# A change to a kernel

A Trainium2 kernel in Tile. Each change is traced through the code before it is run; then its result is given, and at the end why.

## The inputs

From the reference program:

~~~python
D_MODEL = 1024
BATCH = 1
SEQ = 512
DEPTH = 1
HGRN_KDIM = 128
HGRN_VDIM = 128
HGRN_HEADS = D_MODEL // HGRN_KDIM
HGRN_WIDTH = HGRN_HEADS * HGRN_KDIM
GLA_CHUNK = 64
SG_CHUNK = 128
SG_GROUP_CH = 128
SG_GROUPS = D_MODEL // SG_GROUP_CH
SG_WIDTH = SG_GROUPS * SG_GROUP_CH
IN_SPLITS = (HGRN_WIDTH, HGRN_WIDTH, HGRN_WIDTH, HGRN_WIDTH, HGRN_WIDTH,
             SG_WIDTH, SG_WIDTH, SG_WIDTH, D_MODEL, D_MODEL)
IN_WIDTH = 5 * HGRN_WIDTH + 3 * SG_WIDTH + 2 * D_MODEL
RMS_EPS = 1e-6
LN_EPS = 1e-5
LB_FLOOR = 1e-20
CHUNK = 64
MIX_WIDTH = D_MODEL
POOL_WIDTH = MIX_WIDTH // 2
POOL_WINDOWS = (2, 4, 8, 16)
POOL_GROUP = POOL_WIDTH // len(POOL_WINDOWS)
ATTN_HEADS = 8
HEAD_DIM = (MIX_WIDTH - POOL_WIDTH) // ATTN_HEADS
ATTN_WIDTH = ATTN_HEADS * HEAD_DIM
IDX_HEADS = 8
IDX_DIM = 64
TOPK_MAX = 256
Q_BLOCK = 128
ROPE_THETA = 10000.0
MEM_TOKENS = 256
MEM_HEADS = 4
MEM_HEAD_DIM = 128
MEM_WIDTH = MEM_HEADS * MEM_HEAD_DIM
N_GROUPS = 4
EXPERTS_PER_GROUP = 8
def setup_inputs(seed=0):
    out = dict(first_inputs(seed))
    for name, value in second_inputs(seed + 1).items():
        if name != "x":
            out[name + "_2"] = value
    return out
def setup_inputs(seed=0):
    import zlib
    import numpy as np
    out = dict(_drawn_inputs(seed))
    spreads = {}
    factors = {'ln_b': 3.783,
     'q_norm_2': 5.612,
     'k_norm_2': 4.76,
     'idx_k_norm_2': 3.475,
     'xattn_norm_2': 5.247,
     'mem_norm_2': 4.311,
     'xattn_q_norm_2': 5.267,
     'xattn_k_norm_2': 7.776,
     'router_group_b_2': 19.16,
     'router_expert_b_2': 35.247,
     'ffn_norm_2': 8.0}
    for name, (base, spread) in spreads.items():
        noise = np.random.default_rng([zlib.crc32(name.encode()), seed]).standard_normal(out[name].shape)
        drawn = base * np.exp(spread * noise) if base else spread * noise
        out[name] = __import__('jax').numpy.asarray(drawn.astype(out[name].dtype))
    for name, factor in factors.items():
        out[name] = (out[name] * factor).astype(out[name].dtype)
    return out
~~~

## The kernel

This version passes the check below. Parts that the changes do not touch are left out, as marked.

~~~python
import concourse.bass as bass
import concourse.tile as tile
from concourse import mybir
F32 = mybir.dt.float32
F32R = mybir.dt.float32r
BF = mybir.dt.bfloat16
I32 = mybir.dt.int32
U8 = mybir.dt.uint8
AF = mybir.ActivationFunctionType
OP = mybir.AluOpType
AX = mybir.AxisListType
PSUM = bass.MemoryType.PSUM
DRAM = bass.MemoryType.DRAM
S = 512
D = 1024
NEG = -3.0e38
GONE = -3.3e38
NOTOK = 1024.0
def host_consts():
    import numpy as np
    c = {}
    p = np.arange(128)
# ... lines 23 to 42 left out
def ap_of(t, off, dims):
    return bass.AP(tensor=t.tensor, offset=t.offset + off, ap=[t.ap[0]] + [list(d) for d in dims])
def body(tc, I, out, dbg=None, upto=99):
    with tc.tile_pool(name="sb", bufs=1) as sb, tc.tile_pool(name="ps", bufs=2, space=PSUM) as ps, \
            tc.tile_pool(name="dr", bufs=1, space=DRAM) as dr:
        program(tc, I, out, sb, ps, dr, dbg, upto)
def program(tc, I, out, sb, ps, dr, dbg, upto):
    nc = tc.nc
    def dump(name, ap):
        if dbg is not None and name in dbg:
            nc.sync.dma_start(dbg[name], ap)
    def c1(shape, name, dt=F32):
        return sb.tile(shape, dt, name=name)
    def a16(name, dt=F32, shape=(128, 8, 512)):
        return sb.tile(list(shape), dt, name=name, tag="a16", bufs=6)
    def w2(name, shape=(128, 512), dt=F32, bufs=4):
        return sb.tile(list(shape), dt, name=name, tag="s2", bufs=bufs)
    def s4(name, shape=(128, 2, 512), dt=F32):
        return sb.tile(list(shape), dt, name=name, tag="s4", bufs=8)
    def row_bc(ap1, n, name, tag="s4", bufs=8, q=None):
        t = sb.tile([128, n], F32, name=name, tag=tag, bufs=bufs)
        (q or nc.scalar).dma_start(t, bass.AP(tensor=ap1.tensor, offset=ap1.offset, ap=[[0, 128], [1, n]]))
        return t
    def col(ap1, k, name, tag=None, q=None):
        t = sb.tile([128, k], F32, name=name, tag=tag or name, bufs=6 if tag else 1)
        (q or nc.scalar).dma_start(t, bass.AP(tensor=ap1.tensor, offset=ap1.offset, ap=[[1, 128], [128, k]]))
        return t
    mhalf = c1([128, 32], "mhalf")
# ... lines 71 to 74 left out
    def load_x(i):
        xt = s4(f"x{i}", (128, D))
        nc.sync.dma_start(xt, I["x"][0, i * 128:(i + 1) * 128, :])
        xts.append(xt)
    for i in range(2):
        load_x(i)
        if i == 0:
            nw = row_bc(I["norm_w"], D, "nw", q=nc.sync)
            csq = c1([128, 3, 128], "csq")
            nc.sync.dma_start(csq, I["c_sq"])
    ident, adm, iota = csq[:, 0, :], csq[:, 1, :], csq[:, 2, :]
    pend = []
    def flush(keep=0):
        while len(pend) > keep:
            pend.pop(0)()
    def rstd_of(ss, n, k, eps, name):
        r = sb.tile([128, k], F32, name=name, tag="rstd", bufs=6)
        nc.gpsimd.tensor_scalar(r, ss, 1.0 / n, eps, OP.mult, OP.add)
        nc.gpsimd.tensor_tensor(r, r, mhalf[:, :k], OP.pow)
        return r
    def split(src, hi, lo, gain=None, eng=None):
        if gain is None:
            nc.scalar.activation(hi, src, AF.Copy)
            (eng or nc.vector).tensor_tensor(lo, src, hi.bitcast(F32), OP.subtract)
        else:
            nc.scalar.activation(hi, src, AF.Copy, scale=gain)
            nc.vector.scalar_tensor_tensor(lo, src, gain, hi.bitcast(F32), OP.mult, OP.subtract)
    def load_w(src, c0, n, name, kb=8, dst=None, eng=None):
        ncol = src.shape[1]
        if dst is None:
            w = sb.tile([128, 2, kb, n], F32R, name=name, tag="w16", bufs=2)
            dst = (w[:, 0], w[:, 1])
        hi, lo = dst
        k2 = kb // 2
        for b in range(2):
            raw = sb.tile([128, k2, n], F32, name=f"{name}_r{b}", tag="wr", bufs=2)
            nc.sync.dma_start(raw, bass.AP(tensor=src.tensor, offset=src.offset + c0 + b * k2 * 128 * ncol,
                                           ap=[[ncol, 128], [128 * ncol, k2], [1, n]]))
            split(raw, hi[:, b * k2:(b + 1) * k2], lo[:, b * k2:(b + 1) * k2], eng=eng)
        return hi, lo
    def mm3(o, ah, al, bh, bl, first=True, last=True):
        nc.tensor.matmul(o, ah, bh, start=first, stop=False)
        nc.tensor.matmul(o, ah, bl, start=False, stop=False)
        nc.tensor.matmul(o, al, bh, start=False, stop=last)
    def pmm(name):
        return ps.tile([128, 512], F32, name=name, tag="mm", bufs=3)
    def psm(name):
        return ps.tile([128, 512], F32, name=name, tag="sm", bufs=3)
    def ptp(name):
        return ps.tile([128, 512], F32, name=name, tag="tp", bufs=2)
    def proj_T(o, w, c0, act, kb=8, m=128):
        for k in range(kb):
            mm3(o, w[0][:, k, c0:c0 + m], w[1][:, k, c0:c0 + m], act[0][:, k, :], act[1][:, k, :],
                k == 0, k == kb - 1)
    def proj_tok(o, act, i, w, c0, n, ks, kw=None, first=True, last=True):
        kw = ks if kw is None else kw
        for j, (k, k2) in enumerate(zip(ks, kw)):
            mm3(o, act[0][:, k, i * 128:(i + 1) * 128], act[1][:, k, i * 128:(i + 1) * 128],
                w[0][:, k2, c0:c0 + n], w[1][:, k2, c0:c0 + n],
                first and j == 0, last and j == len(ks) - 1)
    def to_T(src, i, dst, nk=8):
        for k0 in range(0, nk, 4):
            p = ptp(f"tp_{dst[0].tensor.name}_{i}_{k0}")
            for k in range(4):
                nc.tensor.transpose(p[:, k * 128:(k + 1) * 128], src[:, (k0 + k) * 128:(k0 + k + 1) * 128], ident)
            pv = p.rearrange("p (k t) -> p k t", k=4)
            split(pv, dst[0][:, k0:k0 + 4, i * 128:(i + 1) * 128], dst[1][:, k0:k0 + 4, i * 128:(i + 1) * 128])
    def sumsq(src, name):
        scr = w2(name + "_s", (128, D), BF)
        ss = sb.tile([128, 1], F32, name=name + "_q", tag="ss", bufs=4)
        nc.scalar.activation(scr, src, AF.Square, accum_out=ss)
        return ss
    def norm_tile(dst, src, wb, name, eps=1e-6):
        r = rstd_of(sumsq(src, name), D, 1, eps, name + "_r")
        nc.vector.scalar_tensor_tensor(dst, src, r, wb, OP.mult, OP.mult)
    def e8(name, shape, dt=F32):
        return sb.tile(list(shape), dt, name=name, tag="e8", bufs=3)
# ... lines 152 to 176 left out
    cmask = sb.tile([128, 6, 64], U8, name="cmask", tag="cm", bufs=1)
# ... lines 178 to 181 left out
    V = a16("V", F32, (128, 4, 1024))
    y = V
    st = {}
    def gla_proj(h):
        hp, j = divmod(h, 2)
        c0 = h * 128
        if j == 0:
# ... lines 189 to 198 left out
            for jj in range(2):
                G = a16(f"G{h + jj}", F32, (128, 8, 512))
                T = e8(f"T{h + jj}", (128, 2048))
# ... lines 202 to 215 left out
            for jj in range(2):
# ... lines 217 to 221 left out
                nc.vector.scalar_tensor_tensor(q, p, float(128 ** -0.5), s, OP.mult, OP.mult)
    def gla_gate(hp):
        wg = load_w(w_in, 4 * D + hp * 256, 256, f"wga{hp}")
        gate = s4(f"gate{hp}", (128, 4, 256))
        for ip in range(2):
            p = pmm(f"pg{hp}_{ip}")
            for ii in range(2):
                proj_tok(p[:, ii * 256:(ii + 1) * 256], hT, 2 * ip + ii, wg, 0, 256, range(8))
            gv = gate[:, 2 * ip:2 * ip + 2, :]
            pv = p.rearrange("p (i c) -> p i c", i=2)
            nc.scalar.activation(gv, pv, AF.Sigmoid)
            nc.vector.tensor_tensor(gv, gv, pv, OP.mult)
        st["gate", hp] = gate
    def gla_scores(h):
# ... lines 236 to 249 left out
        def blocks(kt, qt, name, other=0):
            p = psm(name)
            for c in range(4):
                for j in range(2):
                    k0, q0 = c * 128 + j * 64, c * 128 + (j ^ other) * 64
                    nc.tensor.matmul(p[64 * j:64 * j + 64, c * 64:c * 64 + 64], kt[:, k0:k0 + 64], qt[:, q0:q0 + 64],
                                     start=True, stop=True)
            return p[:, 0:256].rearrange("p (c t) -> p c t", c=4)
        def put(src, other, copy):
            for j in range(2):
                js = slice(64 * j, 64 * j + 64)
                copy(ap_of(G[js], 2048 + (j ^ other) * 64, [[128, 4], [1, 64]]), src[js])
# ... lines 262 to 264 left out
        B = w2(f"B{h}", (128, 4, 64))
        nc.scalar.activation(B, pl, AF.Copy)
        def widen(m):
            nb = 256 // m
            a, sa = toff[m]
            nc.vector.tensor_tensor(
                ap_of(G, 0, [[512, 2], [2 * m, nb], [1, m]]), ap_of(G, 0, [[512, 2], [2 * m, nb], [1, m]]),
                ap_of(T, a + 1, [[sa, 2], [2, nb], [0, m]]), OP.mult)
            nc.vector.tensor_tensor(
                ap_of(G, 1024 + m, [[512, 2], [2 * m, nb], [1, m]]),
                ap_of(G, 1024 + m, [[512, 2], [2 * m, nb], [1, m]]),
                ap_of(T, a + sa, [[-sa, 2], [2, nb], [0, m]]), OP.mult)
# ... lines 277 to 313 left out
    def gla_out(h):
        G, T, q = st[h]
        hp, j = divmod(h, 2)
        sm = st["sm", h]
        gate = st["gate", hp]
        po = psm(f"po{h}")
# ... lines 320 to 328 left out
        ss = sb.tile([128, 4], F32, name=f"oss{h}", tag="ss4", bufs=2)
# ... lines 330 to 336 left out
    def sg_input():
# ... lines 338 to 349 left out
        for i in range(4):
            bst = sb.tile([128, 2, 6], F32, name=f"bst{i}", tag="bst", bufs=2)
# ... lines 352 to 390 left out
    wsT = sb.tile([128, 8, 128], F32, name="wsT", tag="s4", bufs=8)
# ... lines 392 to 420 left out
    yd = dr.tile([2 * S, D], F32, name="yd")
# ... lines 422 to 424 left out
    SC = float(128 ** -0.5)
# ... lines 426 to 431 left out
        pend.append(lambda i=i, xt=xt: to_T(xt, i, (mmT[:, 0], mmT[:, 1])))
# ... lines 433 to 436 left out
    ctok = sb.tile([128, 4], F32, name="ctok", tag="rstd", bufs=6)
    nc.scalar.dma_start(ctok, I["c_tok"])
    rbf = sb.tile([128, 3, 128], BF, name="rbf", tag="cm", bufs=1)
# ... lines 440 to 448 left out
    vm = kvm[:, 1].rearrange("p (i c) -> p i c", i=2)
    def head_norm(p, name, nh, hd):
        t = s4(name)
        nc.scalar.activation(t[:, 0, :], p, AF.Square)
        ss = sb.tile([128, nh], F32, name=name + "_q", tag="ss8", bufs=4)
        nc.vector.tensor_reduce(ss, t[:, 0, :].rearrange("p (h v) -> p h v", h=nh), AX.X, OP.add)
        r = rstd_of(ss, hd, nh, 1e-6, name + "_r")
        nc.vector.tensor_tensor(t[:, 1, :].rearrange("p (h v) -> p h v", h=nh),
                                p.rearrange("p (h v) -> p h v", h=nh), ap_of(r, 0, [[1, nh], [0, hd]]), OP.mult)
        return t
# ... lines 459 to 468 left out
        def turn():
            tp = ptp(f"tkm{c}")
            for h in range(2):
                for i in range(2):
                    nc.tensor.transpose(tp[:, h * 256 + i * 128:h * 256 + i * 128 + 128],
                                        kn[:, i * 256 + h * 128:i * 256 + h * 128 + 128], ident)
            nc.scalar.activation(kmT[:, 2 * c:2 * c + 2, :], tp.rearrange("p (h m) -> p h m", h=2), AF.Copy,
                                 scale=gq[:, 0:1])
# ... lines 477 to 498 left out
    def load_w4(src, name, eng=None):
        ws = [load_w(src, c * 256, 256, f"{name}{c}", eng=eng) for c in range(2)]
        hi, lo = a16(name + "_H", F32R), a16(name + "_L", F32R)
        for c in range(2):
            ws.append(load_w(src, 512 + c * 256, 256, f"{name}{2 + c}",
                             dst=(hi[:, :, c * 256:(c + 1) * 256], lo[:, :, c * 256:(c + 1) * 256]), eng=eng))
        return ws
    def residual(i, c, n, p, xt):
        nc.vector.tensor_tensor(xt[:, c * n:(c + 1) * n], p, xt[:, c * n:(c + 1) * n], OP.add)
    x1d = dr.tile([S, D], F32, name="x1d")
    x2d = dr.tile([S, D], F32, name="x2d")
# ... lines 510 to 518 left out
        def normed(ii):
            i = 2 * ip + ii
            norm_tile(xt[ii], xt[ii], fw, f"nf_{i}")
            nc.sync.dma_start(x1d[i * 128:(i + 1) * 128, :], xt[ii])
            norm_tile(xt[ii], xt[ii], nw, f"n2_{i}")
            pend.append(lambda i=i, x=xt[ii]: to_T(x, i, h2T))
# ... lines 525 to 550 left out
    def rope_gain(ap1, name, t):
        g = row_bc(ap1, 64, name + "_g", tag="s2", bufs=4)
        nc.vector.tensor_tensor(t[:, 0], rope[:, 0], ap_of(g, 0, [[0, 4], [1, 64]]), OP.mult)
        nc.vector.tensor_tensor(t[:, 1, :, 0:32], rope[:, 1, :, 0:32], ap_of(g, 32, [[0, 4], [1, 32]]), OP.mult)
        nc.vector.tensor_tensor(t[:, 1, :, 32:64], rope[:, 1, :, 32:64], ap_of(g, 0, [[0, 4], [1, 32]]), OP.mult)
# ... lines 556 to 578 left out
    sc1 = sb.tile([128, 256], F32, name="sc1", tag="sc1", bufs=1)
    scs = [None, sc1, ksc[:, 1024:1408], ksc[:, 1408:1920]]
    def load_qk(off, c, name):
        return load_w(w_in2, off + c * 256, 256, f"w{name}{c}")
    def qk_unit(w, c, ip, name, tab, norm, put):
        p = pmm(f"p{name}{c}_{ip}")
        for ii in range(2):
            proj_tok(p[:, ii * 256:(ii + 1) * 256], h2T, 2 * ip + ii, w, 0, 256, range(8))
        if norm:
            x = head_norm(p, f"{name}n{c}_{ip}", 8, 64)
        else:
            x = s4(f"{name}x{c}_{ip}")
            nc.scalar.activation(x[:, 1, :], p, AF.Copy)
        ro = rotate(x, tab, 2 * ip, 2, 4, f"{name}o{c}_{ip}", None)
        def turn():
            tp = ptp(f"t{name}{c}_{ip}")
            for pp in range(2):
                for ii in range(2):
                    nc.tensor.transpose(tp[:, pp * 256 + ii * 128:pp * 256 + ii * 128 + 128],
                                        ro[:, ii * 256 + pp * 128:ii * 256 + pp * 128 + 128], ident)
            put(tp.rearrange("p (a t) -> p a t", a=2), c, ip)
        pend.append(turn)
    def put_qi(tp, c, ip):
        nc.scalar.activation(qiT[:, 2 * c:2 * c + 2, ip * 256:(ip + 1) * 256], tp, AF.Copy)
    def put_k(tp, c, ip):
        nc.scalar.activation(kT[:, 2 * c:2 * c + 2, ip * 256:(ip + 1) * 256], tp, AF.Copy)
    def put_q(tp, c, ip):
        nc.scalar.activation(qT[:, 2 * c:2 * c + 2, ip * 256:(ip + 1) * 256], tp, AF.Copy)
# ... lines 607 to 609 left out
    turns = pend[2:]
# ... lines 611 to 631 left out
    kss = sb.tile([128, 4], F32, name="kss", tag="ss8", bufs=4)
# ... lines 633 to 637 left out
    def turn_kz():
        tp = ptp("tkz")
        for i in range(4):
            nc.tensor.transpose(tp[:, i * 128:(i + 1) * 128], kz[:, i].rearrange("p a c -> p (a c)"), ident)
        nc.scalar.activation(kiT, tp, AF.Copy)
    pend.append(turn_kz)
    bias = [adm] + [None] * 3
    def score(i):
        n = 128 * (i + 1)
        acc = scs[i]
        for h in range(8):
            p = psm(f"ps{i}_{h}")
            hs = slice(64 * (h % 2), 64 * (h % 2) + 64)
            nc.tensor.matmul(p[:, :n], qiT[hs, h // 2, i * 128:(i + 1) * 128], kiT[hs, :n], start=True, stop=True)
            rl = w2(f"rl{i}_{h}")
            nc.scalar.activation(rl[:, :n], p[:, :n], AF.Relu)
            if h == 0:
                nc.vector.tensor_scalar(acc, rl[:, :n], wi[:, i, 0:1], 0.0, OP.mult, OP.add)
            else:
                nc.vector.scalar_tensor_tensor(acc, rl[:, :n], wi[:, i, h:h + 1], acc, OP.mult, OP.add)
        nc.vector.tensor_tensor(acc[:, n - 128:n], acc[:, n - 128:n], adm, OP.add)
        bias[i] = acc
    def topk(i):
        acc = bias[i]
        for rd in range(16):
            m8 = sb.tile([128, 8], F32, name=f"m8_{i}_{rd}", tag="m8", bufs=6)
            nc.vector.max(m8, acc)
            nc.vector.match_replace(acc, m8, acc, NEG)
        nc.vector.tensor_scalar(acc, acc, NEG, -1e30, OP.is_gt, OP.mult)
    wk = load_qk(1024, 0, "k")
    qk_unit(wk, 0, 0, "k", rk, True, put_k)
    flush(1)
    score(1)
    qk_unit(wk, 0, 1, "k", rk, True, put_k)
    flush(1)
    score(2)
    wk = load_qk(1024, 1, "k")
    for ip in range(2):
        qk_unit(wk, 1, ip, "k", rk, True, put_k)
        flush(1)
    score(3)
    pcat = a16("pcat", F32R, (128, 2, 4, 512))
    cnt = c1([128, 4, 16], "cnt")
    nc.sync.dma_start(cnt, bass.AP(tensor=I["c_cnt"].tensor, offset=0, ap=[[0, 128], [16, 4], [1, 16]]))
    psc = col(I["pool_scale_2"], 4, "psc", q=nc.sync)
    pw = w2("pw", (128, 4, 128))
    nc.scalar.dma_start(pw, I["pool_w_2"][0].rearrange("g c d -> c g d"))
    pool_in = []
    def pool_unit(c):
        w = load_w(w_in2, c * 256, 256, f"wpu{c}", eng=nc.gpsimd)
        for j in range(2):
            g = 2 * c + j
            p = pmm(f"ppu{g}")
            proj_T(p, w, j * 128, h2T)
            ub = s4(f"pool{g}")
            cs, mx, win = ub[:, 0, :], ub[:, 1, :], 2 << g
            u = w2(f"poolu{g}")
            nc.scalar.activation(u, p, AF.Copy)
            nc.vector.tensor_tensor_scan(cs, u, u, 0.0, OP.add, OP.bypass)
            nc.gpsimd.tensor_tensor(mx[:, win:], cs[:, win:], cs[:, :512 - win], OP.subtract)
            nc.gpsimd.tensor_tensor(mx[:, :win], cs[:, :win], cnt[:, g, :win], OP.mult)
            nc.gpsimd.tensor_tensor(mx[:, :win], mx[:, :win], u[:, :win], OP.subtract)
            nc.vector.scalar_tensor_tensor(mx[:, win:], mx[:, win:], 1.0 / win, u[:, win:], OP.mult, OP.subtract)
            pool_in.append(mx)
            yield
    def pool_out(g):
        pp_ = psm(f"ppm{g}")
        nc.tensor.matmul(pp_, pw[:, g, :], pool_in[g], start=True, stop=True)
        split(pp_, pcat[:, 0, g, :], pcat[:, 1, g, :], psc[:, g:g + 1])
# ... lines 707 to 712 left out
    def v_unit(c, ip):
        p = pmm(f"pvv{c}_{ip}")
        for ii in range(2):
            proj_tok(p[:, ii * 256:(ii + 1) * 256], h2T, 2 * ip + ii, wv2[c], 0, 256, range(8))
        nc.scalar.activation(v[:, 2 * ip:2 * ip + 2, c * 256:(c + 1) * 256],
                             p.rearrange("p (i c) -> p i c", i=2), AF.Copy)
# ... lines 719 to 723 left out
    acat = a16("acat", F32R, (128, 2, 4, 512))
    def attend(i):
        n = 128 * (i + 1)
        po = []
        for pr in range(4):
            pm_ = s4(f"pm{i}_{pr}")
            mx = sb.tile([128, 8], F32, name=f"mx{i}_{pr}", tag="mx8", bufs=6)
            for hh in range(2):
                h = 2 * pr + hh
                p = psm(f"pS{i}_{h}")
                hs = slice(64 * hh, 64 * hh + 64)
                nc.tensor.matmul(p[:, :n], qT[hs, pr, i * 128:(i + 1) * 128], kT[hs, pr, :n], start=True, stop=True)
                nc.vector.tensor_tensor_reduce(out=pm_[:, hh, :n], in0=p[:, :n], in1=bias[i][:, :n], scale=1.0,
                                               scalar=NEG, op0=OP.add, op1=OP.max, accum_out=mx[:, hh:hh + 1])
            nc.scalar.activation(mx[:, 2:4], mx[:, 0:2], AF.Copy, scale=-0.125)
            for hh in range(2):
                nc.scalar.activation(pm_[:, hh, :n], pm_[:, hh, :n], AF.Exp, bias=mx[:, 2 + hh:3 + hh], scale=0.125,
                                     accum_out=mx[:, 4 + hh:5 + hh])
            nc.vector.reciprocal(mx[:, 6:8], mx[:, 4:6])
            for hh in range(2):
                nc.scalar.activation(pm_[:, hh, :n], pm_[:, hh, :n], AF.Copy, scale=mx[:, 6 + hh:7 + hh])
            def gather(pr=pr, pm_=pm_):
                if pr == 0:
                    po.append(pmm(f"pat{i}"))
                pt = s4(f"PT{i}_{pr}")
                for hh in range(2):
                    tp = ptp(f"tP{i}_{pr}_{hh}")
                    for j in range(i + 1):
                        nc.tensor.transpose(tp[:, j * 128:(j + 1) * 128], pm_[:, hh, j * 128:(j + 1) * 128], ident)
                    if hh:
                        nc.scalar.activation(pt[:, hh, :n], tp[:, :n], AF.Copy)
                    else:
                        nc.vector.tensor_copy(pt[:, hh, :n], tp[:, :n])
                for j in range(i + 1):
                    for hh in range(2):
                        h = 2 * pr + hh
                        nc.tensor.matmul(po[0][64 * hh:64 * hh + 64, pr * 128:(pr + 1) * 128],
                                         v[:, j, h * 64:(h + 1) * 64], pt[:, hh, j * 128:(j + 1) * 128],
                                         start=j == 0, stop=j == i)
                if pr == 3:
                    split(po[0].rearrange("p (a t) -> p a t", a=4), acat[:, 0, :, i * 128:(i + 1) * 128],
                          acat[:, 1, :, i * 128:(i + 1) * 128])
            pend.append(gather)
            yield
    def fill_first():
        for c in range(2):
            v_unit(c, 1)
            yield
        for c in range(2):
            yield from pool_unit(c)
            if c == 0:
                topk(3)
        for g in range(4):
            pool_out(g)
        yield
    fill = fill_first()
    for i in range(2):
        for _ in attend(i):
            next(fill, None)
            flush(2)
        if i == 0:
            topk(2)
    for _ in fill:
        pass
    wrt = w2("wrt", (128, 8, 40))
    nc.gpsimd.memset(wrt[:, :, 4:8], 0.0)
# ... lines 790 to 802 left out
    def mix_out(ip):
        xt = [s4(f"xs{2 * ip + ii}", (128, D)) for ii in range(2)]
        for ii in range(2):
            i = 2 * ip + ii
            nc.sync.dma_start(xt[ii], x1d[i * 128:(i + 1) * 128, :])
        def part(p, i, c):
            proj_tok(p, (pcat[:, 0], pcat[:, 1]), i, wo2[c], 0, 256, range(4), last=False)
            proj_tok(p, (acat[:, 0], acat[:, 1]), i, wo2[c], 0, 256, range(4), range(4, 8), first=False)
        def normed(ii):
            i = 2 * ip + ii
            nc.sync.dma_start(x2d[i * 128:(i + 1) * 128, :], xt[ii])
            h = s4(f"h3_{i}", (128, D))
            norm_tile(h, xt[ii], nwx, f"n3_{i}")
            turns.append(lambda i=i, x=h: to_T(x, i, h3T))
        if ip == 0:
            for c in range(4):
                p = pmm(f"pwo2{c}_{ip}")
                for ii in range(2):
                    part(p[:, ii * 256:(ii + 1) * 256], 2 * ip + ii, c)
                for ii in range(2):
                    residual(2 * ip + ii, c, 256, p[:, ii * 256:(ii + 1) * 256], xt[ii])
                yield
            for ii in range(2):
                normed(ii)
        else:
            for ii in range(2):
                for c2 in range(2):
                    p = pmm(f"pwo2{c2}_{ip}_{ii}")
                    for c in range(2):
                        part(p[:, c * 256:(c + 1) * 256], 2 * ip + ii, 2 * c2 + c)
                    residual(2 * ip + ii, c2, 512, p, xt[ii])
                    yield
                normed(ii)
    turns = []
    fill = mix_out(0)
    for i in range(2, 4):
        for k, _ in enumerate(attend(i)):
            flush(2)
            if k % 2 or i == 3:
                next(fill, None)
    flush()
    for _ in fill:
        pass
    h3T = (a16("h3T_h", F32R), a16("h3T_l", F32R))
    for _ in mix_out(1):
        pass
    for f in turns[:2]:
        f()
    pend.extend(turns[2:])
    if dbg is not None and "x2" in dbg:
        nc.sync.dma_start(dbg["x2"], x2d.rearrange("(i p) d -> p i d", p=128))
    if upto <= 2:
        return
# ... lines 856 to 858 left out
    def load_gu(e, name, tag="a16", steps=False):
        gu = sb.tile([128, 2, 8, 256], F32, name=f"gu{name}", tag=tag, bufs=6 if tag == "a16" else 2)
        if name in ("0", "1"):
            fetch = [lambda c=c, w=w: nc.sync.dma_start(gu[:, c], w[e].rearrange("(k p) f -> p k f", p=128))
                     for c, w in enumerate((wge, wue))]
        else:
            fetch = [lambda c=c, w=w: nc.sync.dma_start(gu[:, c].rearrange("p k f -> p (k f)"),
                                                        w[e].rearrange("(p k) f -> p (k f)", p=128))
                     for c, w in enumerate((wge, wue))]
        if steps:
            return gu, fetch
        for f in fetch:
            f()
        return gu
    def load_dn(es, name, tag, steps=False):
        if tag == "wr":
            dn = [sb.tile([128, D], F32, name=f"dn{name}_{f}", tag="wr", bufs=2) for f in range(2)]
# ... lines 876 to 878 left out
        else:
            t = sb.tile([128, len(es), 2, D], F32, name=f"dn{name}", tag=tag, bufs=3 if tag == "e8" else 2)
# ... lines 881 to 889 left out
    PLACES = ((("a16", "a16"), ("e8", "e8")), (("a16", "a16"), ("w16",)), (("a16", "w16"), ("e8", "wr")))
    gus = [load_gu(e, str(e)) for e in range(4)]
    qm = e8("qm", (128, 4, 512))
    wxq = [load_w(I["xattn_wq_2"][0], c * 256, 256, f"wxq{c}") for c in range(2)]
    def xq_unit(c, ip):
        p = pmm(f"pxq{c}_{ip}")
        for ii in range(2):
            proj_tok(p[:, ii * 256:(ii + 1) * 256], h3T, 2 * ip + ii, wxq[c], 0, 256, range(8))
        qn = head_norm(p, f"xqn{c}_{ip}", 4, 128)[:, 1, :]
        def turn():
            tp = ptp(f"txq{c}_{ip}")
            for h in range(2):
                for ii in range(2):
                    nc.tensor.transpose(tp[:, h * 256 + ii * 128:h * 256 + ii * 128 + 128],
                                        qn[:, ii * 256 + h * 128:ii * 256 + h * 128 + 128], ident)
            nc.scalar.activation(qm[:, 2 * c:2 * c + 2, ip * 256:(ip + 1) * 256],
                                 tp.rearrange("p (a t) -> p a t", a=2), AF.Copy)
        pend.append(turn)
    for c in range(2):
        xq_unit(c, 0)
    turns = pend[2:]
    del pend[2:]
    flush()
    pend.extend(turns)
    for c in range(2):
        xq_unit(c, 1)
        flush(2)
    wxo = [load_w(I["xattn_wo_2"][0], c * 512, 512, f"wxo{c}", kb=4) for c in range(2)]
    fx = a16("fx", F32, (128, 4, D))
    nc.sync.dma_start(fx, x2d.rearrange("(i p) d -> p i d", p=128))
    gus.append(load_gu(4, "4"))
    oT = {}
    def xatt(i):
        po = []
        for hp in range(2):
            p = psm(f"pxs{i}_{hp}")
            for hh in range(2):
                h = 2 * hp + hh
                nc.tensor.matmul(p[:, hh * 256:(hh + 1) * 256], qm[:, h, i * 128:(i + 1) * 128], kmT[:, h, :],
                                 start=True, stop=True)
            mx = sb.tile([128, 8], F32, name=f"xmx{i}_{hp}", tag="mx8", bufs=6)
            nc.vector.tensor_reduce(mx[:, 0:2], p.rearrange("p (h m) -> p h m", h=2), AX.X, OP.max)
            nc.vector.tensor_scalar(mx[:, 2:4], mx[:, 0:2], -1.0, None, OP.mult)
            pept = s4(f"xpe{i}_{hp}")
            pe, pt = pept[:, 0, :], pept[:, 1, :]
            for hh in range(2):
                nc.scalar.activation(pe[:, hh * 256:(hh + 1) * 256], p[:, hh * 256:(hh + 1) * 256], AF.Exp,
                                     bias=mx[:, 2 + hh:3 + hh], accum_out=mx[:, 4 + hh:5 + hh])
            nc.vector.reciprocal(mx[:, 6:8], mx[:, 4:6])
            for hh in range(2):
                nc.vector.tensor_scalar(pe[:, hh * 256:(hh + 1) * 256], pe[:, hh * 256:(hh + 1) * 256],
                                        mx[:, 6 + hh:7 + hh], None, OP.mult)
            def gather(hp=hp, pe=pe, pt=pt):
                if hp == 0:
                    po.append(pmm(f"pxo{i}"))
                tp = ptp(f"txp{i}_{hp}")
                for a in range(4):
                    nc.tensor.transpose(tp[:, a * 128:(a + 1) * 128], pe[:, a * 128:(a + 1) * 128], ident)
                nc.vector.tensor_copy(pt, tp)
                for hh in range(2):
                    h = 2 * hp + hh
                    for a in range(2):
                        nc.tensor.matmul(po[0][:, h * 128:(h + 1) * 128], vm[:, a, h * 128:(h + 1) * 128],
                                         pt[:, hh * 256 + a * 128:hh * 256 + a * 128 + 128],
                                         start=a == 0, stop=a == 1)
                if hp == 1:
                    o2 = s4(f"oT{i}", (128, 2, 4, 128), F32R)
                    oT[i] = (o2[:, 0], o2[:, 1])
                    split(po[0].rearrange("p (a t) -> p a t", a=4), o2[:, 0], o2[:, 1])
            pend.append(gather)
            yield
    CAP = 64
    x3d = dr.tile([S, D], F32, name="x3d")
    rs = c1([128, 4], "rs")
    rb = e8("rb", (128, 2048))
    rbo = [0]
    def carve(*shape):
        n = 1
        for x in shape:
            n *= x
        o, rbo[0] = rbo[0], rbo[0] + n
        assert rbo[0] <= 2048
        dims, step = [], n
        for x in shape:
            step //= x
            dims.append([step, x])
        return ap_of(rb, o, dims)
    lg = carve(4, 40)
    def cross_out(i):
        xt = fx[:, i, :]
        scr = w2(f"n4_{i}_s", (128, 512), BF)
        ss = sb.tile([128, 2], F32, name=f"n4_{i}_q", tag="ss", bufs=4)
        for c in range(2):
            p = pmm(f"pwx{c}_{i}")
            for k in range(4):
                mm3(p, oT[i][0][:, k, :], oT[i][1][:, k, :], wxo[c][0][:, k, :], wxo[c][1][:, k, :], k == 0, k == 3)
            residual(i, c, 512, p, xt)
            nc.scalar.activation(scr, xt[:, c * 512:(c + 1) * 512], AF.Square, accum_out=ss[:, c:c + 1])
        nc.gpsimd.tensor_tensor(ss[:, 0:1], ss[:, 0:1], ss[:, 1:2], OP.add)
        r = rs[:, i:i + 1]
        nc.gpsimd.tensor_scalar(r, ss[:, 0:1], 1.0 / D, 1e-6, OP.mult, OP.add)
        nc.gpsimd.tensor_tensor(r, r, mhalf[:, :1], OP.pow)
        nc.sync.dma_start(x3d[i * 128:(i + 1) * 128, :], xt)
        def logits():
            xT = s4(f"x3T{i}", (128, 8, 128))
            for k0 in range(0, 8, 4):
                p = ptp(f"tph4_{i}_{k0}")
                for k in range(4):
                    nc.tensor.transpose(p[:, k * 128:(k + 1) * 128], ap_of(xt, k0 + k, [[8, 128]]), ident)
                pv = p.rearrange("p (k t) -> p k t", k=4)
                if k0:
                    nc.scalar.activation(xT[:, 4:8, :], pv, AF.Copy)
                else:
                    nc.vector.tensor_copy(xT[:, 0:4, :], pv)
            p = psm(f"prt{i}")
            for k in range(8):
                nc.tensor.matmul(p[:, :40], xT[:, k, :], wrt[:, k, :], start=k == 0, stop=k == 7)
            nc.vector.scalar_tensor_tensor(lg[:, i, :], p[:, :40], r, brb, OP.mult, OP.add)
        return logits
    V_ = nc.vector
    R2 = sb.tile([128, 2, 4, 2, 32], F32, name="R2", tag="sc1", bufs=1)
# ... lines 1011 to 1014 left out
    def route(i):
        def top(src, k, b, name):
            m8 = sb.tile([128, 8], F32, name=f"{name}8_{i}", tag="m8", bufs=6)
            V_.max(m8, src)
            V_.tensor_copy(best[:, i, b, 0:k], m8[:, 0:k])
            rest = carve(src.shape[-1])
            V_.match_replace(rest, best[:, i, b, :], src, GONE)
            return rest
# ... lines 1023 to 1056 left out
    def count(i):
        for i2 in range(i + 1):
            nc.tensor.matmul(cnts[:, i * 32:(i + 1) * 32], trib if i2 == i else oneb, mh[:, i2, :],
                             start=i2 == 0, stop=i2 == i)
        vv = carve(2)
        V_.scalar_tensor_tensor(vv, cnts[:, i * 32:i * 32 + 2], 1.0, mh[:, i, 0:2], OP.add, OP.mult)
        V_.tensor_tensor(sel[:, i], ap_of(iota, 1, [[0, 2], [1, 64]]), ap_of(vv, 0, [[1, 2], [0, 64]]), OP.is_equal)
    def place(i):
        Cn = carve(2, 32)
        V_.tensor_tensor(Cn, ohs[:, :, i, :], ap_of(cnts, i * 32, [[0, 2], [1, 32]]), OP.mult)
        V_.tensor_reduce(pos[:, i, :], Cn, AX.X, OP.add)
        V_.tensor_tensor(am[:, i], ap_of(iota, 0, [[0, 2], [1, 64]]), ap_of(pos, i * 2, [[1, 2], [0, 64]]), OP.is_equal)
    def lists_of(p, i, src):
        for j in range(2):
            for par in range(2):
                nc.tensor.matmul(p[64 * par:64 * par + 64, 0:16], am[:, i, j, :],
                                 ap_of(src[:, j, i, :], par, [[2, 16]]),
                                 start=j == 0 and i == 0, stop=j == 1 and i == 3)
    for i in range(4):
        for _ in xatt(i):
            flush(3)
        if i > 1:
            pend.append(cross_out(i - 2))
    flush()
    pend.append(cross_out(2))
    flush()
    lgs = cross_out(3)
    for i in range(3):
# ... lines 1085 to 1088 left out
    lgs()
    if dbg is not None and "x3" in dbg:
        nc.sync.dma_start(dbg["x3"], fx)
    if upto <= 3:
        return
    gates = route(3)
    rows0 = [pmm(f"rows0_{half}") for half in range(2)]
    def rows_of(i):
        for k in range(8):
            nc.tensor.matmul(rows0[k // 4][:, (k % 4) * 128:(k % 4 + 1) * 128], fx[:, i, k * 128:(k + 1) * 128],
                             sel[:, i].rearrange("p e s -> p (e s)"), start=i == 0 and k % 4 == 0,
                             stop=i == 3 and k % 4 == 3)
# ... lines 1101 to 1111 left out
    def tokens(p, n, name):
        src = sb.tile([128, n], I32, name=name + "_i", tag=name[:2] + "_i")
        V_.tensor_scalar(src, p, NOTOK, None, OP.add)
        e = sb.tile([128, n], F32, name=name + "_e", tag=name[:2] + "_e")
        V_.tensor_scalar(e, p, NOTOK, None, OP.add)
        return src, e
    def places(p, n):
        row, rowf = c1([128, n], "row", I32), c1([128, n], "rowf")
        V_.tensor_scalar(row, p, NOTOK, None, OP.add)
        V_.tensor_scalar(rowf, p, NOTOK, None, OP.add)
        src, e = c1([128, n], "srci", I32), c1([128, n], "srcf")
        V_.tensor_scalar(e, rowf, float(S), -float(S), OP.is_ge, OP.mult)
        V_.tensor_tensor(e, e, rowf, OP.add)
        V_.tensor_copy(src, e)
        return row, src, e
# ... lines 1127 to 1129 left out
    def fetch_rows(h, sidx):
        nc.gpsimd.indirect_dma_start(out=h, out_offset=None, in_=x3d,
                                     in_offset=bass.IndirectOffsetOnAxis(ap=sidx, axis=0),
                                     bounds_check=S - 1, oob_is_err=False)
    def turn_rows(h, name):
        for k0 in range(0, 8, 4):
            tp = ptp(f"thg{name}_{k0}")
            for k in range(4):
                nc.tensor.transpose(tp[:, k * 128:(k + 1) * 128], ap_of(h, k0 + k, [[8, 128]]), ident)
            yield tp
    def expert_up(rows, r, gate, ws, name, between=None):
        m = 128 // len(ws)
        hT_ = s4(f"hgT{name}", (128, 8, 128))
        for k0, tp in zip((0, 4), rows):
            V_.tensor_tensor(hT_[:, k0:k0 + 4, :], tp.rearrange("p (k t) -> p k t", k=4),
                             ap_of(fcol0 if name == "0" else fcol, k0, [[1, 4], [0, 128]]), OP.mult)
        pg = pmm(f"pgu{name}")
        for k in range(8):
            if between and k == 2:
                between()
            for a, (gu, _) in enumerate(ws):
                nc.tensor.matmul(pg[m * a:m * a + m, :], hT_[:, k, m * a:m * a + m],
                                 ap_of(gu, k * 256, [[2048, 2], [1, 256]]), start=k == 0, stop=k == 7)
        sh = w2(f"sh{name}")
        sa = sh[:, 0:256]
        nc.scalar.activation(sa, pg[:, 0:256], AF.Silu, scale=r)
        V_.scalar_tensor_tensor(sa, sa, gate, pg[:, 256:512], OP.mult, OP.mult)
        return sh
    def expert_down(sh, ws, src, name, last=False, row=None):
        m = 128 // len(ws)
        sa, hd = sh[:, 0:256], sh[:, 256:512].rearrange("p (f t) -> p f t", f=2)
        tp = ptp(f"thd{name}")
        for f in range(2):
            nc.tensor.transpose(tp[:, f * 128:(f + 1) * 128], ap_of(sa, f, [[2, 128]]), ident)
        nc.scalar.activation(hd, tp[:, :256].rearrange("p (f t) -> p f t", f=2), AF.Copy)
        if row is not None:
            yr = s4(f"yr{name}", (128, D))
            for half in range(2):
                hs = slice(half * 512, half * 512 + 512)
                po = psm(f"pdn{name}_{half}")
                for f in range(2):
                    for a, (gu, dn) in enumerate(ws):
                        nc.tensor.matmul(po[m * a:m * a + m, :], hd[:, f, m * a:m * a + m], dn[f][:, hs],
                                         start=f == 0, stop=f == 1)
                if half:
                    V_.tensor_copy(yr[:, hs], po)
                else:
                    nc.scalar.activation(yr[:, hs], po, AF.Copy)
            nc.gpsimd.indirect_dma_start(out=yd, out_offset=bass.IndirectOffsetOnAxis(ap=row, axis=0), in_=yr,
                                         in_offset=None, bounds_check=2 * S - 1, oob_is_err=False)
            return None
        yh, yl = s4(f"yh{name}", (128, D), F32R), s4(f"yl{name}", (128, D), F32R)
        put = []
        def down(half):
            hs = slice(half * 512, half * 512 + 512)
            po = psm(f"pdn{name}_{half}")
            for f in range(2):
                for a, (gu, dn) in enumerate(ws):
                    nc.tensor.matmul(po[m * a:m * a + m, :], hd[:, f, m * a:m * a + m], dn[f][:, hs],
                                     start=f == 0, stop=f == 1)
            split(po, yh[:, hs], yl[:, hs])
        def where():
            put.append(w2(f"put{name}", dt=F32R))
            for i in range(4):
                V_.tensor_scalar(put[0][:, i * 128:(i + 1) * 128], iota, float(128 * i), src, OP.add, OP.is_equal)
        def add(i, half):
            p = (pmm if half else psm)(f"pad{name}_{i}_{half}")
            hs = slice(half * 512, half * 512 + 512)
            pi = put[0][:, i * 128:(i + 1) * 128]
            nc.tensor.matmul(p, pi, yh[:, hs], start=True, stop=False)
            nc.tensor.matmul(p, pi, yl[:, hs], start=False, stop=True)
            V_.tensor_tensor(fx[:, i, hs], fx[:, i, hs], p, OP.add)
        def add_rows():
            where()
            for i in range(4):
                for half in range(2):
                    add(i, half)
        if last:
            where()
            for half in range(2):
                down(half)
            results()
            for half in range(2):
                hs = slice(half * 512, half * 512 + 512)
                for i in range(4):
                    add(i, half)
                    nc.sync.dma_start(out[0, i * 128:(i + 1) * 128, hs], fx[:, i, hs])
            return None
        for half in range(2):
            down(half)
        return add_rows
    row, srci, srcf = places(plist[:, 0:16], 16)
    def results():
        ys = [sb.tile([128, 4, D], F32, name=f"yt{j}", tag=tag, bufs=n)
              for j, (tag, n) in enumerate((("w16", 2), ("a16", 6)))]
        for i in range(4):
            for j in range(2):
                t = ys[j][:, i, :]
                nc.sync.dma_start(t, yd[j * S + i * 128:j * S + (i + 1) * 128, :])
            nc.gpsimd.tensor_tensor(ys[0][:, i, :], ys[0][:, i, :], ys[1][:, i, :], OP.add)
        for i in range(4):
            V_.tensor_tensor(fx[:, i, :], fx[:, i, :], ys[0][:, i, :], OP.add)
    for r in range(1, 4):
        fetch_rows(hg[r % 3], srci[:, r:r + 1])
# ... lines 1234 to 1236 left out
    def other_lists():
        for c in range(2):
            p = psm(f"pgl{c}")
            for i in range(4):
                lists_of(p, i, R2[:, :, :, c, :])
            V_.tensor_copy(grs[:, c, :], p[:, 0:16])
        pall = psm("pall")
        for i in range(4):
            nc.tensor.matmul(pall[:, 0:32], oneb, mh[:, i, :], start=i == 0, stop=i == 3)
        V_.tensor_reduce(nmx, pall[:, 0:32], AX.X, OP.max)
        V_.tensor_copy(nmi, nmx)
    add_rows = None
    ONEHOT = (2, 5, 8, 11, 14, 15)
    for r in range(16):
        es, (gtags, dtags), last = (2 * r, 2 * r + 1), PLACES[r % 3], r == 15
        gu, fetch = [], []
        for e, tag in zip(es, gtags):
            if e < len(gus):
                gu.append(gus[e])
            else:
                t, f = load_gu(e, str(e), tag, True)
                gu.append(t)
                fetch += f
        dn = []
        for x, tag in enumerate(dtags):
            d, f = load_dn(es if len(dtags) == 1 else es[x:x + 1], f"{r}_{x}", tag, True)
            dn += d
            fetch += f
        for f in fetch:
            f()
        ws = list(zip(gu, dn))
        rows = turn_rows(hg[r % 3], f"{r}") if r else rows0
        sh = expert_up(rows, grs[:, 1, r:r + 1], grs[:, 0, r:r + 1], ws, f"{r}",
                       None if r else other_lists)
        if r and r + 3 < 16:
            fetch_rows(hg[r % 3], srci[:, r + 3:r + 4])
        if add_rows:
            add_rows()
        add_rows = expert_down(sh, ws, srcf[:, r:r + 1], f"{r}", last, None if r in ONEHOT else row[:, r:r + 1])
    nval = nc.values_load(nmi[0:1, 0:1], min_val=0, max_val=S)
    ecnt = c1([128, 1], "ecnt")
    nc.vector.memset(ecnt, 0.0)
    posx = c1([128, 4, 2], "posx")
    with tc.If(nval > CAP):
        with tc.For_i(0, 32, 1) as e:
            ws = [(load_gu(e, "x"), load_dn([e], "x", "w16")[0])]
            ov = w2("ov")
            sel, t, ams = ov[:, 0:32], ov[:, 32:160].rearrange("p (i e) -> p i e", i=4), ov[:, 160:288]
# ... lines 1285 to 1287 left out
            for j in range(2):
                rx = sb.tile([128, 4, 3], F32, name=f"rx{j}v", tag=f"rx{j}")
# ... lines 1290 to 1294 left out
            for rr in range(4):
# ... lines 1296 to 1303 left out
                gx_ = sb.tile([128, 2], F32, name=f"lx{rr}_g", tag="lx_g")
# ... lines 1305 to 1310 left out
def kernel(**inputs):
# ... lines 1312 to 1318 left out
    arrays, I = {}, {}
    for name, a in host.items():
        a = np.ascontiguousarray(a)
        arrays["in_" + name] = a
        I[name] = nc.dram_tensor("in_" + name, a.shape, mybir.dt.from_np(a.dtype), kind="ExternalInput").ap()
    out = nc.dram_tensor("out", (1, S, D), F32, kind="ExternalOutput").ap()
# ... lines 1325 to 1329 left out
~~~

## The check

Each version is built for the chip and then run in the instruction-level simulator with its race detector on. The run must end, and the outputs must be finite and agree with the reference within bounds. A version can fail by a data race, a semaphore race, a deadlock, NaN or inf, wrong values, a read of memory that it has not written, or a refusal by the build. The simulator fills memory that was never written with NaN and refuses most reads of bytes that still belong to an earlier tile. Tile gives a tile its slot at its first write; tiles of one tag take their slots in the order in which the code first writes them, while other ready work may be reordered; a deadlock over slots is found when the kernel is built.

## Change 1, to the kernel above

~~~diff
--- before.py
+++ after.py
@@ -84,6 +84,11 @@
             nc.sync.dma_start(csq, I["c_sq"])
     ident, adm, iota = csq[:, 0, :], csq[:, 1, :], csq[:, 2, :]
     pend = []
+    def behind(step):
+        seconds.add(step)
+        at = next((j + 1 for j, f in enumerate(pend) if f not in seconds), len(pend))
+        pend.insert(at, step)
+    seconds = set()
     def flush(keep=0):
         while len(pend) > keep:
             pend.pop(0)()
@@ -669,7 +674,7 @@
     flush(1)
     score(1)
     qk_unit(wk, 0, 1, "k", rk, True, put_k)
-    flush(1)
+    flush(2)
     score(2)
     wk = load_qk(1024, 1, "k")
     for ip in range(2):
@@ -754,15 +759,17 @@
                         nc.scalar.activation(pt[:, hh, :n], tp[:, :n], AF.Copy)
                     else:
                         nc.vector.tensor_copy(pt[:, hh, :n], tp[:, :n])
-                for j in range(i + 1):
-                    for hh in range(2):
-                        h = 2 * pr + hh
-                        nc.tensor.matmul(po[0][64 * hh:64 * hh + 64, pr * 128:(pr + 1) * 128],
-                                         v[:, j, h * 64:(h + 1) * 64], pt[:, hh, j * 128:(j + 1) * 128],
-                                         start=j == 0, stop=j == i)
-                if pr == 3:
-                    split(po[0].rearrange("p (a t) -> p a t", a=4), acat[:, 0, :, i * 128:(i + 1) * 128],
-                          acat[:, 1, :, i * 128:(i + 1) * 128])
+                def values():
+                    for j in range(i + 1):
+                        for hh in range(2):
+                            h = 2 * pr + hh
+                            nc.tensor.matmul(po[0][64 * hh:64 * hh + 64, pr * 128:(pr + 1) * 128],
+                                             v[:, j, h * 64:(h + 1) * 64], pt[:, hh, j * 128:(j + 1) * 128],
+                                             start=j == 0, stop=j == i)
+                    if pr == 3:
+                        split(po[0].rearrange("p (a t) -> p a t", a=4), acat[:, 0, :, i * 128:(i + 1) * 128],
+                              acat[:, 1, :, i * 128:(i + 1) * 128])
+                behind(values)
             pend.append(gather)
             yield
     def fill_first():
@@ -770,17 +777,19 @@
             v_unit(c, 1)
             yield
         for c in range(2):
-            yield from pool_unit(c)
+            for j, _ in enumerate(pool_unit(c)):
+                if c or j:
+                    pool_out(2 * c + j - 1)
+                yield
             if c == 0:
                 topk(3)
-        for g in range(4):
-            pool_out(g)
+        pool_out(3)
         yield
     fill = fill_first()
     for i in range(2):
         for _ in attend(i):
             next(fill, None)
-            flush(2)
+            flush(3)
         if i == 0:
             topk(2)
     for _ in fill:
@@ -837,8 +846,8 @@
     fill = mix_out(0)
     for i in range(2, 4):
         for k, _ in enumerate(attend(i)):
-            flush(2)
-            if k % 2 or i == 3:
+            flush(3)
+            if k >= 2 or i == 3:
                 next(fill, None)
     flush()
     for _ in fill:
@@ -905,19 +914,6 @@
             nc.scalar.activation(qm[:, 2 * c:2 * c + 2, ip * 256:(ip + 1) * 256],
                                  tp.rearrange("p (a t) -> p a t", a=2), AF.Copy)
         pend.append(turn)
-    for c in range(2):
-        xq_unit(c, 0)
-    turns = pend[2:]
-    del pend[2:]
-    flush()
-    pend.extend(turns)
-    for c in range(2):
-        xq_unit(c, 1)
-        flush(2)
-    wxo = [load_w(I["xattn_wo_2"][0], c * 512, 512, f"wxo{c}", kb=4) for c in range(2)]
-    fx = a16("fx", F32, (128, 4, D))
-    nc.sync.dma_start(fx, x2d.rearrange("(i p) d -> p i d", p=128))
-    gus.append(load_gu(4, "4"))
     oT = {}
     def xatt(i):
         po = []
@@ -946,18 +942,35 @@
                 for a in range(4):
                     nc.tensor.transpose(tp[:, a * 128:(a + 1) * 128], pe[:, a * 128:(a + 1) * 128], ident)
                 nc.vector.tensor_copy(pt, tp)
-                for hh in range(2):
-                    h = 2 * hp + hh
-                    for a in range(2):
-                        nc.tensor.matmul(po[0][:, h * 128:(h + 1) * 128], vm[:, a, h * 128:(h + 1) * 128],
-                                         pt[:, hh * 256 + a * 128:hh * 256 + a * 128 + 128],
-                                         start=a == 0, stop=a == 1)
-                if hp == 1:
-                    o2 = s4(f"oT{i}", (128, 2, 4, 128), F32R)
-                    oT[i] = (o2[:, 0], o2[:, 1])
-                    split(po[0].rearrange("p (a t) -> p a t", a=4), o2[:, 0], o2[:, 1])
+                def values():
+                    for hh in range(2):
+                        h = 2 * hp + hh
+                        for a in range(2):
+                            nc.tensor.matmul(po[0][:, h * 128:(h + 1) * 128], vm[:, a, h * 128:(h + 1) * 128],
+                                             pt[:, hh * 256 + a * 128:hh * 256 + a * 128 + 128],
+                                             start=a == 0, stop=a == 1)
+                    if hp == 1:
+                        o2 = s4(f"oT{i}", (128, 2, 4, 128), F32R)
+                        oT[i] = (o2[:, 0], o2[:, 1])
+                        split(po[0].rearrange("p (a t) -> p a t", a=4), o2[:, 0], o2[:, 1])
+                behind(values)
             pend.append(gather)
             yield
+    for c in range(2):
+        xq_unit(c, 0)
+    turns = pend[2:]
+    del pend[2:]
+    flush()
+    pend.extend(turns)
+    first = xatt(0)
+    for c in range(2):
+        xq_unit(c, 1)
+        flush(2)
+        next(first)
+    wxo = [load_w(I["xattn_wo_2"][0], c * 512, 512, f"wxo{c}", kb=4) for c in range(2)]
+    fx = a16("fx", F32, (128, 4, D))
+    nc.sync.dma_start(fx, x2d.rearrange("(i p) d -> p i d", p=128))
+    gus.append(load_gu(4, "4"))
     CAP = 64
     x3d = dr.tile([S, D], F32, name="x3d")
     rs = c1([128, 4], "rs")
@@ -1073,8 +1086,10 @@
                                  ap_of(src[:, j, i, :], par, [[2, 16]]),
                                  start=j == 0 and i == 0, stop=j == 1 and i == 3)
     for i in range(4):
-        for _ in xatt(i):
-            flush(3)
+        for _ in (xatt(i) if i else first):
+            flush(4)
+        if not i:
+            flush(4)
         if i > 1:
             pend.append(cross_out(i - 2))
     flush()
@@ -1155,7 +1170,7 @@
         nc.scalar.activation(sa, pg[:, 0:256], AF.Silu, scale=r)
         V_.scalar_tensor_tensor(sa, sa, gate, pg[:, 256:512], OP.mult, OP.mult)
         return sh
-    def expert_down(sh, ws, src, name, last=False, row=None):
+    def expert_down(sh, ws, src, name, last=False, row=None, hold=False, held=None):
         m = 128 // len(ws)
         sa, hd = sh[:, 0:256], sh[:, 256:512].rearrange("p (f t) -> p f t", f=2)
         tp = ptp(f"thd{name}")
@@ -1192,12 +1207,15 @@
             put.append(w2(f"put{name}", dt=F32R))
             for i in range(4):
                 V_.tensor_scalar(put[0][:, i * 128:(i + 1) * 128], iota, float(128 * i), src, OP.add, OP.is_equal)
+        def terms(i, half):
+            hs = slice(half * 512, half * 512 + 512)
+            return [(put[0][:, i * 128:(i + 1) * 128], t[:, hs]) for t in (yh, yl)]
         def add(i, half):
             p = (pmm if half else psm)(f"pad{name}_{i}_{half}")
             hs = slice(half * 512, half * 512 + 512)
-            pi = put[0][:, i * 128:(i + 1) * 128]
-            nc.tensor.matmul(p, pi, yh[:, hs], start=True, stop=False)
-            nc.tensor.matmul(p, pi, yl[:, hs], start=False, stop=True)
+            ts = (held(i, half) if held else []) + terms(i, half)
+            for x, (a, b) in enumerate(ts):
+                nc.tensor.matmul(p, a, b, start=x == 0, stop=x == len(ts) - 1)
             V_.tensor_tensor(fx[:, i, hs], fx[:, i, hs], p, OP.add)
         def add_rows():
             where()
@@ -1217,6 +1235,9 @@
             return None
         for half in range(2):
             down(half)
+        if hold:
+            where()
+            return terms
         return add_rows
     row, srci, srcf = places(plist[:, 0:16], 16)
     def results():
@@ -1270,9 +1291,10 @@
                        None if r else other_lists)
         if r and r + 3 < 16:
             fetch_rows(hg[r % 3], srci[:, r + 3:r + 4])
-        if add_rows:
+        if add_rows and not last:
             add_rows()
-        add_rows = expert_down(sh, ws, srcf[:, r:r + 1], f"{r}", last, None if r in ONEHOT else row[:, r:r + 1])
+        add_rows = expert_down(sh, ws, srcf[:, r:r + 1], f"{r}", last, None if r in ONEHOT else row[:, r:r + 1],
+                               r == 14, add_rows if last else None)
     nval = nc.values_load(nmi[0:1, 0:1], min_val=0, max_val=S)
     ecnt = c1([128, 1], "ecnt")
     nc.vector.memset(ecnt, 0.0)
~~~

### Trace

1. Hunks in order.
 - `behind` and `seconds`: order of `pend` only.
 - `flush(2)` before `score(2)`: one k turn held longer.
 - `attend`: value matmuls (bank `pat`, tag mm) and the `acat` split become `values`.
 - `fill_first`: `pool_out` interleaved; `flush(3)`.
 - Attend 2/3 loop: `flush(3)`, and `k >= 2` for `mix_out(0)`.
 - `xatt`: the same split into `values`; `xatt(0)` starts among the xq units; `flush(4)`.
 - `expert_down`: `hold`, `held`, `terms`; round 14's one-hot terms join round 15's PSUM sums.

2. `behind`. It inserts after the first entry not in `seconds`, else at the end. Closures: `values` uses `pr`, `pt`, `hp` of its own `gather` call, and `i`, `po` of its own generator call. `h` and `hh` are assigned inside it. No late binding remains. `seconds` is bound before any call.

3. `flush(2)` before `score(2)`. The preceding `flush(1)` leaves one entry, the turn t0, so `turn_kz` has run, and so has anything queued ahead of t0. The second unit makes [t0,t1]; nothing pops. The next unit's `flush(1)` pops both. t0 and t1 write only `kT` through `put_k`, and `score(2)` reads `qiT`, `kiT`, `wi`. Two `ro` results stay live instead of one. `rotate` is left out, so their tag is not visible; a growth of one tile is all that can be said.

4. `attend`, queue by hand with no leftover. Attend(0), pr 0 to 2: [g0,g1,g2]. At pr 3: pop g0, giving [g1,v0,g2,g3]; pop g1, giving [v0,g2,v1,g3]; pop v0, ending [g2,v1,g3]. In attend(1), pr 0: pop g2 then v1, ending [g3,v2,g0']. At pr 1: pop g3 and v2, ending [g0',v3,g1']. Each trip thereafter pops one gather and one values. One or two leftover turns at the start would pop first and reach the same state by pr 3 (lines 707 to 712 and 719 to 723 are left out).

5. Does `values` run before `po[0]` exists, or interleave two `pat` tiles? g0' creates pat1 while v3 of pat0 is pending, but pat1's first write is in v0', which pops after v3. Slots are given at first write, so in code order pat0 is complete before pat1 takes one. With one fill tile open at a time, three mm slots suffice. Start flags and columns in each group are unchanged.

6. Does `mix_out(0)` read `acat` for tokens 128 to 255 before the split of attend(1)? The queue ends attend(1) as [g2,v1,g3]. Attend(2), k=0: g2 and v1 pop, leaving [g3,v2,g0]. At k=1: g3 and v2 pop, leaving [g0,v3,g1]; v3, holding the split, is still pending. At k=2: g0 pops, then v3. `next(fill)` comes after that flush, and `if k >= 2 or i == 3` withholds it at k=1, where the old `k % 2` would have read too early. Closed by that line. `mix_out(1)` follows the full `flush()`.

7. Number of fill trips: old k=1,3 and new k=2,3 each give two in attend(2), then four in attend(3). The fifth `next` is the `normed` part in both versions.

8. Tag s4, eight slots. In attend's steady state, when a new `pt` is written, the live tiles are pm(g), pt(v), pm(next g), pm(new) and the new pt: five. The old count was four. In attend(0) and (1), pool tiles were kept until the end: four pools plus four gave eight in the passing code. Now pool g is released by `pool_out(g)` after unit g+1, so at most two pools plus five give seven.

9. Attend 2/3 with `mix_out(0)`: five plus two `xs` tiles gives seven; after `normed`, five plus h3_0 and h3_1 gives seven. At `normed` itself, [g1,v0,g2] holds three tiles and xs, xs, h another three. Is there a further persistent s4 tile, such as `nwx`? Its line is left out. One such tile fills eight exactly; two would be one more than the slots by this count. The printed lines show no second one.

10. `pool_out` indices: c=0, j=1 gives 0; c=1 gives 1 and 2; then `pool_out(3)`. `pool_in[g]` is appended before the yield that precedes each call. `pcat` and `pw` exist already. The seventh `next(fill, None)` of the attend(0) and attend(1) loop issues `pool_out(3)`, before any `mix_out`.

11. `xatt(0)` early. After the flush, pend is [x0,x1], the ip 0 turns. Unit (0,1): [x0,x1,y0]; `flush(2)` pops x0. `next(first)` reads `qm` heads 0 and 1, tokens 0 to 127, which x0 wrote. Unit (1,1): [x1,y0,g0,y1]; x1 and y0 pop. The second `next` reads heads 2 and 3, which x1 wrote. pend is [g0,y1,g1].

12. Main loop. i=0: `first` has no yields left and `flush(4)` pops nothing. i=1, hp 0: four entries, no pop, reading ip 0 tokens. hp 1: g0 pops, v0 goes after y1, y1 pops, leaving [v0,g1,g0',g1']. So `xatt(2)`, reading tokens 256 on, follows both y0 and y1. i=2: v0 pops; then g1, g0' and v1 pop, setting `oT[0]` just before `cross_out(0)`. i=3, hp 0: g1', v0', g0'' and v1' pop, setting `oT[1]` before `cross_out(1)`. The last trip leaves [L0,v1'',G0,G1], then L1 is appended; `flush()` sets `oT[2]` and `oT[3]` through V1. No KeyError, and no `qm` read before its write.

13. Slots there. At v1: p01, p10, p11, p20, p21 and `o2` make six s4 tiles; other trips hold about five. Tag mm: one `pxo` open plus `pwx` in turn. `pxo1` is first written in v0', after v1 finished `pxo0`. `mx` is not read by the gathers, so six mx8 slots suffice.

14. Rounds 14 and 15. `ONEHOT` holds both, so round 14 gets `row` as None, skips the branch `if row is not None` and returns `terms` after `where()`. Round 13 is not in `ONEHOT`, so `add_rows` is None at r=14. At r=15, `if add_rows and not last` skips the call and the list function goes in as `held`. Four matmuls per bank: the first with start, the last with stop, all F32R by F32R with 512 columns, one bank. The Trainium skill's PSUM page has the first matmul clear the bits and later ones add; no other group uses that tile. Each `fx` slice is added once, with both rounds' rows.

15. Lifetimes: put14 stays in s2 beside sh15 and put15, three of four slots. yh14, yl14, yh15, yl15 and hgT15 are five s4 tiles; three `hg` tiles, if s4 (declaration left out), give eight, not nine. yl14 is finished by round 14's `down` splits.

16. Weighing. No certain fault was found. The riskiest access is `mix_out(0)` reading `acat` rows of attend(1), closed by `if k >= 2 or i == 3` after v3 pops. The remaining doubt is s4 occupancy against undisplayed persistent tiles, which would show as a deadlock at build. The forecast is a pass.

Verdict before the run: it passes the check (chance of passing: 85 in 100).

### Result

The version passed the check.

## Why change 1 passed

A near version read memory that it had not written, or went out of bounds:

~~~text
RuntimeError: Attempt to read data for sbuf tensor acat_7586 (id: 581) accessed memory that's potentially conflicting with
  - mT_l_5708 (line 57, 
~~~

From that version to this one:

~~~diff
--- before.py
+++ after.py
@@ -848,5 +848,5 @@
         for k, _ in enumerate(attend(i)):
             flush(3)
-            if k % 2 or i == 3:
+            if k >= 2 or i == 3:
                 next(fill, None)
     flush()
~~~

The weakest place is `mix_out(0)`, which reads `acat` for tokens 0 to 255. Attention block 1 writes tokens 128 to 255 of it only in the last `values`, under `if pr == 3`.

With `behind` and `flush(3)`, attend(1) ends with the queue [g2, v1, g3]. In attend(2) the k=0 flush leaves [g3, v2, g0], and the k=1 flush leaves [g0, v3, g1]. The split in v3 runs in the k=2 flush, and `next(fill, None)` comes after that flush. `if k >= 2 or i == 3` therefore starts the fill after the split.

The near version differs only in `if k % 2 or i == 3`, so its fill starts at k=1 with v3 still queued. The code then puts the `acat` read before the write, and Tile has no earlier write of those bytes to order it behind. The message names this tile: a read of `acat_7586` that conflicts with `mT_l_5708`, likely the earlier holder of the slot.

The old kernel could use `k % 2`: its `gather` did matmuls and split in one step, and `flush(2)` at k=1 had popped g3. The rule, from the code and the message, is that a read must stand after its write in the order the Python code issues them.

On a chip. No chip run of this version is shown, and a pass in the simulator leaves that open.

The trace in hindsight. The forecast was right. Step 6 decided it: its queue at k=1, [g0,v3,g1], and the pop of v3 at k=2 recount correctly, and the near version's run confirms that `k % 2` reads too early.

Three steps leaned on left-out lines for their slot counts: step 3 on `rotate`, step 9 on further lasting s4 tiles such as `nwx`, and step 15 on the declaration of `hg`. The pass settles that none of these made a slot deadlock; it does not give the actual occupancy.

To carry over. When a queued step is split in two and the queue is flushed less deeply, replay the queue by hand up to the first reader of the late half's output, and check that the reader's trip comes after the pop that writes it.
